# A change to a kernel

A Trainium2 kernel in raw Bass. Each change is traced through the code before it is run; then its result is given, and at the end why.

## The inputs

From the reference program:

~~~python
D_MODEL = 1024
BATCH = 1
SEQ = 256
DEPTH = 2
CHUNK = 64
N_A = DEPTH // 2
N_B = DEPTH - N_A
RET_HEADS = 4
RET_DK = D_MODEL // RET_HEADS
RET_DV = 2 * RET_DK
RET_V = RET_HEADS * RET_DV
MLA_HEADS = 8
QK_NOPE = 128
QK_ROPE = 64
V_HEAD = 128
Q_LORA = 256
KV_LORA = 128
Q_BLOCK = 128
N_EXPERTS = 16
N_GROUPS = 4
EXPERTS_PER_GROUP = N_EXPERTS // N_GROUPS
TOP_K = 2
D_EXPERT = 512
ROPE_THETA = 10000.0
EPS = 1e-6
kernel_name = "yoco_retention_mla_grouped_moe"
_drawn_inputs = setup_inputs
def setup_inputs(seed: int = 0) -> dict:
    key = jax.random.key(seed)
    ks = jax.random.split(key, 32)
    f32 = jnp.float32
    D = D_MODEL
    def nrm(k, shape, fan_in, mult=1.0):
        return jax.random.normal(k, shape, f32) * (mult * fan_in ** -0.5)
    def gain(k, shape):
        return 1.0 + 0.02 * jax.random.normal(k, shape, f32)
    offset = jax.random.randint(ks[2], (BATCH, 1), 0, 4096, dtype=jnp.int32)
    positions = offset + jnp.arange(SEQ, dtype=jnp.int32)[None, :]
    return {
        "x": jax.random.normal(ks[0], (BATCH, SEQ, D), f32),
        "c": jax.random.normal(ks[1], (BATCH, D), f32),
        "positions": positions,
        "w_mod": nrm(ks[3], (DEPTH, D, 6 * D), D, 0.5),
        "b_mod": 0.02 * jax.random.normal(ks[4], (DEPTH, 6 * D), f32),
        "norm_mix": gain(ks[5], (DEPTH, D)),
        "norm_ffn": gain(ks[6], (DEPTH, D)),
        "ret_w_in": nrm(ks[7], (N_A, D, 2 * D + 2 * RET_V), D),
        "ret_w_out": nrm(ks[8], (N_A, RET_V, D), RET_V),
        "w_mod_kv": nrm(ks[9], (D, 2 * D), D, 0.5),
        "b_mod_kv": 0.02 * jax.random.normal(ks[10], (2 * D,), f32),
        "norm_kv": gain(ks[11], (D,)),
        "mla_w_kv_a": nrm(ks[12], (D, KV_LORA + QK_ROPE), D),
        "mla_kv_norm": gain(ks[13], (KV_LORA,)),
        "mla_w_kv_b": nrm(ks[14], (KV_LORA, MLA_HEADS * (QK_NOPE + V_HEAD)), KV_LORA),
        "mla_w_q_a": nrm(ks[15], (N_B, D, Q_LORA), D),
        "mla_q_norm": gain(ks[16], (N_B, Q_LORA)),
        "mla_w_q_b": nrm(ks[17], (N_B, Q_LORA, MLA_HEADS * (QK_NOPE + QK_ROPE)), Q_LORA),
        "mla_w_o": nrm(ks[18], (N_B, MLA_HEADS * V_HEAD, D), MLA_HEADS * V_HEAD),
        "router_w": nrm(ks[19], (D, N_EXPERTS), D),
        "router_b": 0.01 * jax.random.normal(ks[20], (N_EXPERTS,), f32),
        "moe_w_gate": nrm(ks[21], (DEPTH, N_EXPERTS, D, D_EXPERT), D),
        "moe_w_up": nrm(ks[22], (DEPTH, N_EXPERTS, D, D_EXPERT), D),
        "moe_w_down": nrm(ks[23], (DEPTH, N_EXPERTS, D_EXPERT, D), D_EXPERT),
        "final_norm": gain(ks[24], (D,)),
    }
def setup_inputs(seed=0):
    import zlib
    import numpy as np
    out = dict(_drawn_inputs(seed))
    spreads = {}
    factors = {'b_mod_kv': 4.69,
     'norm_kv': 8.0,
     'mla_kv_norm': 8.0,
     'mla_q_norm': 8.0,
     'final_norm': 2.86}
    for name, (base, spread) in spreads.items():
        noise = np.random.default_rng([zlib.crc32(name.encode()), seed]).standard_normal(out[name].shape)
        drawn = base * np.exp(spread * noise) if base else spread * noise
        out[name] = __import__('jax').numpy.asarray(drawn.astype(out[name].dtype))
    for name, factor in factors.items():
        out[name] = (out[name] * factor).astype(out[name].dtype)
    return out
~~~

## The kernel

This version passes the check below. Parts that the changes do not touch are left out, as marked.

~~~python
from contextlib import ExitStack
import numpy as np
import concourse.bass as bass
from concourse import mybir
F32 = mybir.dt.float32
I32 = mybir.dt.int32
ALU = mybir.AluOpType
ACT = mybir.ActivationFunctionType
AX = mybir.AxisListType
P = 128
D = 1024
KT = D // P
SEQ = 256
TT = SEQ // P
# ... lines 15 to 17 left out
HALF = ROPE // 2
QL, KVL = 256, 128
# ... lines 20 to 26 left out
RING = 6
C_IDENT = 0
C_TRI = C_IDENT + P
C_ONES = C_TRI + P
# ... lines 31 to 57 left out
MODV = [(0, 0), (0, 1), (0, 2), (0, 3), (0, 4), (0, 5), (2, 0), (2, 1)] + [(1, i) for i in range(6)]
FIRST_MOD = 4
N_MOD = 2 * len(MODV)
MOD_COL = {0: 0, 1: 48, 2: 96}
GATES = {(0, 2): 0, (0, 5): 1, (1, 2): 2, (1, 5): 3}
ROWV = [v for v in MODV[FIRST_MOD // 2:] if v not in GATES]
# ... lines 64 to 87 stand in the diff
N_RET = len(STREAM)
OUTSIDE = 4
ARENA = 11520
MOE_AT = [N_RET, N_RET + 6 * PAIRS - OUTSIDE + 6]
MLA_AT = N_RET + 6 * PAIRS - OUTSIDE
MLA_ITEMS = ["kva", "qa", "kvb", "qb", "wo0", "wo1"]
AT = {item: i for i, item in enumerate(STREAM)}
AT.update({(name, 0): MLA_AT + i for i, name in enumerate(MLA_ITEMS)})
def build_kernel(nc, t, out):
    with ExitStack() as ctx:
        def sb(name, shape, dt=F32):
            return ctx.enter_context(nc.sbuf_tensor(name, shape, dt))
        def sem(name):
            return ctx.enter_context(nc.semaphore(name))
        ring = sb("ring", [P, RING, 4096])
        h = sb("h", [P, TT, D])
        y = sb("y", [P, TT, D])
        xnT = sb("xnT", [P, KT, SEQ])
        acc = sb("acc", [P, TT, D])
        gate = sb("gate", [P, 4, D])
        part = sb("part", [P, 2, D])
        cst = sb("cst", [P, C_ALL])
# ... lines 110 to 115 stand in the diff
        modc = sb("modc", [P, 112])
        scale = sb("scale", [P, 5, KT])
        wr = sb("wr", [P, KT, 32])
        br = sb("br", [P, NE])
        stat = sb("stat", [P, 32])
        msq, var, root, rstd = stat[:, 0:4], stat[:, 4:8], stat[:, 8:12], stat[:, 12:16]
# ... lines 122 to 145 left out
        trig = take(1024).rearrange("p (w f s) -> p w f s", w=2, f=2)
# ... lines 147 to 166 left out
        ang, turns, rem, crem = (qT[:, 2 * i:2 * i + 2, :] for i in range(4))
# ... lines 168 to 198 left out
        bank = [ctx.enter_context(nc.psum_tensor(f"bank{i}", [P, 512], F32)) for i in range(8)]
        mla_bank = bank[4:] + bank[:4]
        att_bank = [mla_bank[7], mla_bank[0], mla_bank[5]]
        ident = cst[:, C_IDENT:C_IDENT + P]
        tri = cst[:, C_TRI:C_TRI + P]
        ones = cst[:, C_ONES:C_ONES + P]
        slots0 = cst[:, C_SLOT:C_SLOT + SLOTS]
        def tok(tt):
            return slice(tt * P, (tt + 1) * P)
        def slot(i):
            return ring[:, i % RING, :]
        kr_w = slot(MLA_AT)[:, 2048:4096].rearrange("p (f k n) -> p f k n", f=2, k=KT)
        qr_w = slot(MLA_AT + 3)[:, 3072:4096].rearrange("p (f k n) -> p f k n", f=2, k=2)
        landed = [[sem(f"landed{f}_{i}") for i in range(RING)] for f in range(2)]
# ... lines 213 to 220 stand in the diff
        squares, meansq, roots, y_ready = (sem(n) for n in ("squares", "meansq", "roots", "y_ready"))
        y_turned, xn_dve, xn_act = sem("y_turned"), sem("xn_dve"), sem("xn_act")
        scales_ready, rows_copied, vecs_turned, vecs_ready = (
            sem(n) for n in ("scales_ready", "rows_copied", "vecs_turned", "vecs_ready"))
        mod_step, mod_sum, mod_folded, mod_stored = (
            sem(n) for n in ("mod_step", "mod_sum", "mod_folded", "mod_stored"))
        win_done, rope_mult, rope_done, v_copied, g_silu = (
            sem(n) for n in ("win_done", "rope_mult", "rope_done", "v_copied", "g_silu"))
        ret_scores, inner_ready, o_done, o_var, o_root, o_norm, yh_ready, yh_turned, yT_copied = (
            sem(n) for n in ("ret_scores", "inner_ready", "o_done", "o_var", "o_root", "o_norm",
                             "yh_ready", "yh_turned", "yT_copied"))
        mix_done, h_prod, h_ready = sem("mix_done"), sem("h_prod"), sem("h_ready")
        logits, sig_ready, chosen_ready, ranked, bounds_ready = (
            sem(n) for n in ("logits", "sig_ready", "chosen_ready", "ranked", "bounds_ready"))
        stored = sem("stored")
        cpad_cleared, mod_parts = sem("cpad_cleared"), sem("mod_parts")
        wr_cleared, logit_parts, parts_copied = sem("wr_cleared"), sem("logit_parts"), sem("parts_copied")
        rope_w = sem("rope_w")
        ck_raw, kr_raw, qa_raw, lat_sq, lat_ms, lat_root, lat_norm, lat_turned, ckT_ready, qaT_ready = (
            sem(n) for n in ("ck_raw", "kr_raw", "qa_raw", "lat_sq", "lat_ms", "lat_root", "lat_norm",
                             "lat_turned", "ckT_ready", "qaT_ready"))
        kv_done, kv_act, kv_dve, qb_done, qb_act, qb_dve, kr_mult, kr_ready, qr_mult, qr_ready = (
            sem(n) for n in ("kv_done", "kv_act", "kv_dve", "qb_done", "qb_act", "qb_dve", "kr_mult",
                             "kr_ready", "qr_mult", "qr_ready"))
        att_masked, att_top = sem("att_masked"), sem("att_top")
        att_score, att_max, att_exp, att_prob, prob_turned, probT_ready, att_o, oT_ready = (
            sem(n) for n in ("att_score", "att_max", "att_exp", "att_prob", "prob_turned",
# ... lines 248 to 251 left out
        moe = [{n: sem(f"{n}{l}") for n in MOE} for l in range(2)]
        class Count:
            def __init__(self, s):
                self.s, self.n = s, 0
            def step(self, eng, ins):
                self.n += 1
                ins.then_inc(self.s, 1)
                eng.wait_ge(self.s, self.n)
        block = ctx.enter_context(nc.Block())
        @block.sync
        def _(sp):
            def source(kind, n):
# ... lines 264 to 273 stand in the diff
                    return t["mla_w_kv_a"].rearrange("(p k) n -> p k n", p=P)
                if kind == "qa":
                    return t["mla_w_q_a"][0].rearrange("(p k) n -> p k n", p=P)
                if kind == "kvb":
                    return t["mla_w_kv_b"].rearrange("(k p) n -> p k n", p=P)
                if kind == "qb":
                    return t["mla_w_q_b"][0].rearrange("(k p) n -> p k n", p=P)
                n = int(kind[2])
                return t["mla_w_o"][0, n * 512:(n + 1) * 512, :].rearrange("(k p) n -> p k n", p=P)
            def load(i, src, halves=(0, 1)):
                if len(src.shape) == 4:
                    dst = slot(i).rearrange("p (a k n) -> p a k n", a=2, k=2)
                    for f in halves:
                        sp.dma_start(dst[:, f], src[:, f]).then_inc(landed[f][i % RING], 16)
                    return
                k, n = src.shape[1], src.shape[2]
                dst = slot(i)[:, 0:k * n].rearrange("p (k n) -> p k n", k=k)
                for f in halves:
                    ks, ns = slice(0, k), slice(f * n // 2, (f + 1) * n // 2)
                    if k > 1:
                        ks, ns = slice(f * k // 2, (f + 1) * k // 2), slice(0, n)
                    sp.dma_start(dst[:, ks, ns], src[:, ks, ns]).then_inc(landed[f][i % RING], 16)
# ... lines 296 to 301 left out
            def released(i):
                kind, n = STREAM[i] if i < N_RET else (MLA_ITEMS[i - MLA_AT], 0)
                s, v = {"mod": (mod_sum, n + 1), "win": (win_done, 2 * n + 2), "wout": (wo_used, n + 1),
                        "kva": (kr_raw, 1), "qa": (qa_raw, 1), "kvb": (kv_done, 8), "qb": (qb_done, 6),
                        "wo0": (wo_used, 4), "wo1": (mix_done, 8)}[kind]
                if (kind, n) == ("wout", 3):
                    s, v = mix_done, 4
# ... lines 309 to 320 stand in the diff
                for j in range(4):
                    released(base - RING + j)
                    load(base + j, matrix(l, 0, j))
                if l == 0:
                    sp.wait_ge(o_done, 2 * RH)
                else:
                    sp.wait_ge(att_o, MH)
                sp.dma_start(down0.rearrange("p (a k) n -> p a k n", a=2), matrix(l, 0, 4)).then_inc(spare_in[0], 16)
                last = matrix(l, 0, 5)
                sp.dma_start(down1[0], last[:, 0]).then_inc(spare_in[1], 16)
# ... lines 331 to 333 left out
                sp.wait_ge(h_ready, 4 * l + 4)
                sp.dma_start(down1[1], last[:, 1]).then_inc(spare_in[1], 16)
                sp.wait_ge(bounds_ready, l + 1)
                def reload(i, pair, begun):
                    for f in range(2):
                        sp.wait_ge((S["gate_half"], S["gate_done"])[f], begun)
# ... lines 340 to 402 left out
        def _(pe):
            def arrived(i, extra=None, halves=(0, 1)):
                v = 16 * (i // RING + 1)
                for f in halves:
                    pe.wait_ge(landed[f][i % RING], v if extra is None else extra * 16 + v)
            def keep_warm(n, b):
                for _ in range(n):
                    pe.matmul(bank[b][:], ones, cst[:, 0:512], start=True, stop=True)
            def turn_y(n):
                for tt in range(TT):
                    pe.wait_ge(y_ready, 2 * n + tt + 1)
                    for b in range(4):
                        for f in range(2):
                            k = 2 * b + f
                            ins = pe.transpose(bank[4 + b][:, f * SEQ + tt * P:f * SEQ + (tt + 1) * P],
                                               y[:, tt, k * P:(k + 1) * P], ident)
                        if tt == TT - 1:
                            ins.then_inc(y_turned, 1)
            pe.wait_ge(cst_in, 16)
            pe.wait_ge(small_in, 16 * 3)
# ... lines 423 to 445 stand in the diff
                    pe.wait_ge(mod_stored, MOD_STORED[(v, n)] - 1)
                pe.matmul(bank[5][:], ones, part[:, v % 2, n * 512:(n + 1) * 512], start=True, stop=True).then_inc(mod_folded, 1)
            def mod_gather(m):
                v, half = divmod(m, 2)
                if half == 0:
                    if MODV[v - 1] in GATES and 2 * (v - 1) >= FIRST_MOD:
                        gate_sum(v - 1, 1)
                    return
                pe.wait_ge(mod_sum, m + 1)
                if MODV[v] in GATES:
                    gate_sum(v, 0)
                    return
                row = ROWV.index(MODV[v])
                at = C_ROW + P - 1 - row
                for g in range(2):
# ... lines 461 to 479 stand in the diff
                    pe.wait_ge(yT_copied, 2 * hd + g)
                for j in range(2):
                    for tt in range(TT):
# ... lines 483 to 500 stand in the diff
                    pe.wait_ge(o_norm, 2 * hd)
                if r < 4:
                    for b in range(2):
                        for f in range(2):
                            c = (2 * b + f) * P
                            for k in range(KT):
                                ins = pe.matmul(pair[b][:, f * SEQ:(f + 1) * SEQ], w[:, k, c:c + P], xnT[:, k, :],
                                                start=(k == 0), stop=(k == KT - 1))
                        ins.then_inc(win_done, 1)
                else:
                    for tt in range(TT):
# ... lines 512 to 514 left out
                        ins.then_inc(win_done, 1)
                if r >= 4 and r % 2 == 0:
# ... lines 517 to 520 left out
                        pe.wait_ge(inner_ready, 2 * hd)
                    for f in range(2):
                        pe.matmul(bank[6][:, 0:SEQ], kT[:, 2 * hd + f, 0:P], qT[:, 2 * hd + f, :],
                                  start=(f == 0), stop=(f == 1))
                    for f in range(2):
# ... lines 526 to 534 stand in the diff
                    turn_head(hd - 1, 1)
                if r >= 4 and r % 2 == 1:
                    pe.wait_ge(g_silu, 2 * hd + 2)
                    pe.wait_ge(v_copied, 2 * hd + 2)
                    pe.wait_ge(inner_ready, 2 * hd + 2)
# ... lines 540 to 844 left out
        def _(act):
            A = act.activation
            act.dma_start(cst[:, 0:C_DECAY], t["constants"][:, 0:C_DECAY]).then_inc(cst_in, 16)
            act.dma_start(rows[13:15, :], t["norm_mix"]).then_inc(small_in, 16)
            act.dma_start(posi, t["positions"].to_broadcast([P, SEQ])).then_inc(pos_in, 16)
            act.dma_start(late[0:2, :], t["b_mod_kv"].rearrange("(r c) -> r c", c=D)).then_inc(gains_in, 16)
            act.dma_start(late[2:4, :], t["norm_ffn"]).then_inc(gains_in, 16)
            act.dma_start(late[4:5, :], t["norm_kv"].unsqueeze(0)).then_inc(gains_in, 16)
            act.dma_start(gains[0:1, :], t["mla_kv_norm"].rearrange("(r c) -> r c", c=P)).then_inc(gains_in, 16)
            act.dma_start(gains[1:3, :], t["mla_q_norm"].rearrange("l (r c) -> (l r) c", c=P)).then_inc(gains_in, 16)
            def late_loads():
                act.dma_start(cst[:, C_DECAY:C_ALL], t["constants"][:, C_DECAY:C_ALL]).then_inc(decay_in, 16)
                act.wait_ge(wr_cleared, 1)
                act.dma_start(wr[:, :, 0:NE], t["router_w"].rearrange("(p k) n -> p k n", p=P)).then_inc(router_in, 16)
                act.dma_start(br[:], t["router_b"].unsqueeze(0).to_broadcast([P, NE])).then_inc(router_in, 16)
                for i, (l, g) in enumerate(((0, 2), (0, 5), (1, 2), (1, 5))):
                    act.dma_start(gate[:, i, :], t["b_mod"][l:l + 1, g * D:(g + 1) * D].to_broadcast([P, D])).then_inc(gb_in, 16)
            def squares_of(n):
                if n == 2 or n == 4:
                    l = n // 2 - 1
# ... lines 865 to 871 stand in the diff
                        act.wait_ge(moe[l]["h_added"], total * 4 + 3 + tt)
                    A(y[:, tt, :], h[:, tt, :], ACT.Square, accum_out=msq[:, tt:tt + 1]).then_inc(squares, 1)
                    act.wait_ge(meansq, 2 * n + tt + 1)
                    A(root[:, tt:tt + 1], var[:, tt:tt + 1], ACT.Sqrt).then_inc(roots, 1)
            def modulate(n, dst, which, shift):
                for b in (1, 3):
                    act.wait_ge(y_turned, 4 * n + b + 1)
                    for f in range(2):
                        k = 2 * b + f
                        A(dst[:, k, :], bank[4 + b][:, f * SEQ:(f + 1) * SEQ], ACT.Identity,
                          bias=modc[:, shift + k:shift + k + 1],
                          scale=scale[:, which, k:k + 1]).then_inc(xn_act, 1)
# ... lines 884 to 901 stand in the diff
                    for tt in range(TT):
                        act.wait_ge(win_done, 2 * r + tt + 1)
                        if hd >= 2:
                            act.wait_ge(o_done, 2 * (hd - 1))
                        A(vh[:, hd % 2, tt, :], bank[tt][:], ACT.Copy).then_inc(v_copied, 1)
                    if hd:
                        copy_head(hd - 1, 0)
                if r >= 4 and r % 2 == 1:
                    for tt in range(TT):
                        act.wait_ge(win_done, 2 * r + tt + 1)
# ... lines 912 to 917 left out
                if r >= 4 and r % 2 == 1:
                    act.wait_ge(o_var, hd + 1)
                    A(root[:, 0:2], var[:, 0:2], ACT.Sqrt).then_inc(o_root, 1)
# ... lines 921 to 924 left out
            def experts(l):
# ... lines 926 to 932 left out
                with act.Fori(0, PAIRS) as pair:
                    begin = act.value_load(bounds[l][0:1, bass.ds(pair, 1)], min_val=0, max_val=ROUNDS * PAIRS)
                    end = act.value_load(bounds[l][0:1, bass.ds(pair + 1, 1)], min_val=1, max_val=ROUNDS * PAIRS)
                    with act.Fori(begin, end) as u:
                        act.wait_ge(S["gathered"], u * 2 + 2)
                        for j in range(4):
                            k = 4 + j
                            ins = A(xgT[:, k, :], bank[5][:, tok(j)], ACT.Identity,
                                    bias=modc[:, MOD_COL[l] + 24 + k:MOD_COL[l] + 25 + k],
                                    scale=scale[:, 1 + 2 * l, k:k + 1])
# ... lines 943 to 987 left out
            def head_out(hd):
                act.wait_ge(att_o, hd + 1)
                A(oT[:, hd, :], mla_bank[3 + hd % 2][:, 0:SEQ], ACT.Copy).then_inc(oT_ready, 1)
# ... lines 991 to 1001 left out
        def _(dve):
            own = Count(dstep)
            def inverse_rms(n, tt):
                one = slice(tt, tt + 1)
                dve.wait_ge(squares, 2 * n + tt + 1)
                dve.tensor_scalar(var[:, one], msq[:, one], 1.0 / D, EPS, ALU.mult, ALU.add).then_inc(meansq, 1)
                dve.wait_ge(roots, 2 * n + tt + 1)
                own.step(dve, dve.reciprocal(rstd[:, one], root[:, one]))
# ... lines 1010 to 1017 stand in the diff
                    for f in range(2):
                        k = 2 * b + f
                        dve.tensor_scalar(dst[:, k, :], bank[4 + b][:, f * SEQ:(f + 1) * SEQ], scale[:, which, k:k + 1],
                                          modc[:, shift + k:shift + k + 1], ALU.mult, ALU.add).then_inc(xn_dve, 1)
            own.step(dve, dve.memset(zeros[:], 0.0))
# ... lines 1023 to 1028 stand in the diff
            own.step(dve, dve.tensor_scalar(ang[:, 1, :], posf, cst[:, C_FREQ + 1:C_FREQ + 2], None, ALU.mult))
            nearest = 12582912.0
            own.step(dve, dve.tensor_scalar(turns, ang, float(1 / (2 * np.pi)), nearest, ALU.mult, ALU.add))
            own.step(dve, dve.tensor_scalar(turns, turns, nearest, None, ALU.subtract))
            first = 6.28125
            second = float(np.float32(round((2 * np.pi - first) * 2 ** 22) / 2 ** 22))
            third = float(2 * np.pi - first - second)
# ... lines 1036 to 1038 left out
            dve.tensor_scalar(rem, rem, -3.1415925, 3.1415925, ALU.max, ALU.min).then_inc(angles_ready, 1)
            dve.wait_ge(angles_ready, 1)
            own.step(dve, dve.scalar_tensor_tensor(crem, rem, -1.0, rem, ALU.mult, ALU.max))
            dve.tensor_scalar(crem, crem, -1.0, float(np.pi / 2), ALU.mult, ALU.add).then_inc(angles_ready, 1)
            steps = Count(mod_step)
            def mod_main(m):
                v, half = divmod(m, 2)
# ... lines 1046 to 1057 stand in the diff
                    dve.wait_ge(mod_folded, FOLDED_ALL[v - 2])
                for k in range(4):
                    c = cpad[:, 4 * half + k, 0:1]
                    if half == 0 and k == 0:
                        ins = dve.tensor_scalar(o, w[:, k, :], c, None, ALU.mult)
                    else:
                        ins = dve.scalar_tensor_tensor(o, w[:, k, :], c, o, ALU.mult, ALU.add)
                    if half == 0 or k < 3:
                        steps.step(dve, ins)
                if half == 0:
                    dve.sem_inc(mod_sum, 1)
                else:
                    ins.then_inc(mod_sum, 1)
            def gate_store(v, n):
                dve.wait_ge(mod_folded, FOLDED[(v, n)])
                dve.wait_ge(gb_in, 16 * 4)
                o = gate[:, GATES[MODV[v]], n * 512:(n + 1) * 512]
                dve.tensor_tensor(o, bank[5][:], o, ALU.add).then_inc(mod_stored, 1)
            def mod_store(m):
                v, half = divmod(m, 2)
                if half == 0:
                    if MODV[v - 1] in GATES:
# ... lines 1080 to 1106 stand in the diff
                    mod_main(m)
                if r < 4:
                    for b in range(2):
                        n = 2 * r + b
                        dve.wait_ge(win_done, n + 1)
# ... lines 1112 to 1118 stand in the diff
                        ins.then_inc(rope_mult, 1)
                if r >= 4 and r % 2 == 0:
                    dec = cst[:, C_DECAY + hd * SEQ:C_DECAY + (hd + 1) * SEQ]
                    dve.wait_ge(ret_scores, hd + 1)
                    dve.wait_ge(decay_in, 16)
                    dve.tensor_tensor(inner[:, 0:SEQ], bank[6][:, 0:SEQ], dec, ALU.mult).then_inc(inner_ready, 1)
                    dve.tensor_tensor(inner[:, SEQ:SEQ + P], bank[6][:, SEQ:SEQ + P], dec[:, 0:P], ALU.mult).then_inc(inner_ready, 1)
                for m in ROUND_MODS[r]:
                    mod_store(m)
                if r >= 4 and r % 2 == 1:
# ... lines 1129 to 1132 left out
                    dve.tensor_scalar(var[:, 0:2], mv[:, :, 1], EPS, None, ALU.add).then_inc(o_var, 1)
# ... lines 1134 to 1150 left out
            for w, b in VECS:
                c = MOD_COL[w] + KT * b
                n = ROWV.index((w, b))
                src = bank[6][:, 0:64].rearrange("p (k r) -> p r k", k=KT)[:, n:n + 2]
                bias = (gcol[:, :, 0:2] if w == 2 else cols[:, :, 1 + 6 * w + b:3 + 6 * w + b]).rearrange("p k v -> p v k")
# ... lines 1156 to 1339 left out
        def _(pool):
# ... lines 1341 to 1359 left out
            for f in range(2):
                src = kva[:, :, KVL + f * HALF:KVL + (f + 1) * HALF]
# ... lines 1362 to 1396 left out
~~~

## The check

Each version is built for the chip and then run in the instruction-level simulator with its race detector on. The run must end, and the outputs must be finite and agree with the reference within bounds. A version can fail by a data race, a semaphore race, a deadlock, NaN or inf, wrong values, a read of memory that it has not written, or a refusal by the build. The simulator fills memory that was never written with NaN and refuses most reads of bytes that still belong to an earlier tile.

## Change 1, to the kernel above

~~~diff
--- before.py
+++ after.py
@@ -64,24 +64,30 @@
 VECS = [(0, 3), (2, 0), (1, 0), (1, 3)]
 FOLDED = {}
 for _v, _w in enumerate(MODV):
-    for _half in range(2 if _w in GATES else 1):
+    for _half in range(2 if _w in GATES or 2 * _v < FIRST_MOD else 1):
         FOLDED[(_v, _half)] = len(FOLDED) + 1
 MOD_STORED = {}
 for _v, _w in enumerate(MODV):
-    for _half in range(2 if _w in GATES else 0 if 2 * _v >= FIRST_MOD else 1):
+    for _half in range(2 if _w in GATES or 2 * _v < FIRST_MOD else 0):
         MOD_STORED[(_v, _half)] = len(MOD_STORED) + 1
 FOLDED_ALL = [max(n for (w, _), n in FOLDED.items() if w == v) for v in range(len(MODV))]
 LAST_ROW = max(v for v in range(len(MODV)) if MODV[v] not in GATES)
 N_ROWS, N_LATE = 15, 5
 WIN = [0, 2, 1, 3] + [b for h in range(RH) for b in (4 + h, 8 + h)]
-STREAM = [("mod", m) for m in range(FIRST_MOD)]
-MODS_PER_ROUND = (0, 1, 1, 2, 2, 2, 2, 2, 2, 2, 2, 2)
+EARLY = 3
+STREAM = [("mod", 0), ("mod", 1), ("win", 0), ("win", 1), ("win", 2), ("mod", 2), ("mod", 3)]
+MODS_PER_ROUND = (0, 0, 1, 3, 2, 2, 2, 2, 2, 2, 2, 2)
 ROUND_MODS = []
 _m = FIRST_MOD
 for _r in range(12):
     ROUND_MODS.append(list(range(_m, _m + MODS_PER_ROUND[_r])))
     _m += len(ROUND_MODS[-1])
-    STREAM += [("win", _r)] + [("mod", m) for m in ROUND_MODS[-1]]
+    if _r >= EARLY:
+        STREAM.append(("win", _r))
+    if _r > EARLY:
+        STREAM += [("mod", m) for m in ROUND_MODS[-1]]
+    elif _r == EARLY:
+        STREAM += [("mod", m) for m in range(FIRST_MOD, _m)]
 LAST_MODS = list(range(_m, N_MOD))
 STREAM += [("wout", i) for i in range(3)] + [("mod", m) for m in LAST_MODS[:3]] + [("wout", 3)]
 STREAM += [("mod", m) for m in LAST_MODS[3:]]
@@ -110,6 +116,7 @@
         rows, late = acc[0:N_ROWS, 0, :], acc[0:N_LATE, 1, :]
         gains = sb("gains", [3, P])
         cols = sb("cols", [P, KT, N_ROWS])
+        cols_n = sb("cols_n", [P, KT, N_ROWS])
         gcol = sb("gcol", [P, KT, N_LATE])
         lat_gain = sb("lat_gain", [P, 3])
         cpad = sb("cpad", [P, KT, 32])
@@ -213,8 +220,10 @@
         spare_in = [sem(f"spare_in{i}") for i in range(2)]
         wo_used = sem("wo_used")
         gains_in, gains_turned, gcol_copied = (sem(n) for n in ("gains_in", "gains_turned", "gcol_copied"))
-        small_in, x_in, pos_in, cst_in, decay_in, gb_in, fn_in, router_in = (
-            sem(n) for n in ("small_in", "x_in", "pos_in", "cst_in", "decay_in", "gb_in", "fn_in", "router_in"))
+        x_in = [sem(f"x_in{i}") for i in range(TT)]
+        small_in, pos_in, cst_in, decay_in, gb_in, fn_in, router_in = (
+            sem(n) for n in ("small_in", "pos_in", "cst_in", "decay_in", "gb_in", "fn_in", "router_in"))
+        raw_dve, raw_act = sem("raw_dve"), sem("raw_act")
         rows_turned, cols_copied, c_silu = (sem(n) for n in ("rows_turned", "cols_copied", "c_silu"))
         angles_ready, trig_ready = sem("angles_ready"), sem("trig_ready")
         dstep = sem("dstep")
@@ -264,10 +273,13 @@
                 if kind == "mod":
                     m, b = MODV[n // 2]
                     w = t["w_mod_kv"] if m == 2 else t["w_mod"][m]
+                    if n < FIRST_MOD:
+                        c = (1 - n % 2) * D + (n // 2) * 512
+                        return w[:, c:c + 512].rearrange("(p k) n -> p k n", p=P)
                     return w[:, b * D:(b + 1) * D].rearrange("(p k) n -> p k n", p=P)[:, 4 * (n % 2):4 * (n % 2) + 4, :]
                 if kind == "win":
                     b = WIN[n]
-                    return t["ret_w_in"][0, :, b * 512:(b + 1) * 512].rearrange("(p k) n -> p k n", p=P)
+                    return t["ret_w_in"][0, :, b * 512:(b + 1) * 512].rearrange("(k p) n -> p k n", p=P)
                 if kind == "wout":
                     return t["ret_w_out"][0, n * 512:(n + 1) * 512, :].rearrange("(p k) n -> p k n", p=P)
                 if kind == "kva":
@@ -309,12 +321,24 @@
                 sp.wait_ge(s, v)
             sp.dma_start(rows[0:1, :], t["c"]).then_inc(small_in, 16)
             sp.dma_start(rows[1:13, :], t["b_mod"].rearrange("l (r c) -> (l r) c", c=D)).then_inc(small_in, 16)
-            for i, (kind, n) in enumerate(STREAM):
-                if i >= RING:
-                    released(i - RING)
+            for tt in range(TT):
+                sp.dma_start(h[:, tt, :], t["x"][0, tok(tt), :]).then_inc(x_in[tt], 16)
+            def first(kind, n, halves=(0, 1)):
+                load(AT[(kind, n)], source(kind, n), halves)
+            first("mod", 0)
+            first("mod", 1)
+            first("win", 0, (0,))
+            first("win", 1, (0,))
+            first("mod", 2)
+            released(0)
+            first("mod", 3)
+            first("win", 2, (0,))
+            for r in range(EARLY):
+                first("win", r, (1,))
+            for i in range(AT[("win", EARLY)], N_RET):
+                kind, n = STREAM[i]
+                released(i - RING)
                 load(i, source(kind, n))
-                if i == 1:
-                    sp.dma_start(h[:], t["x"].rearrange("b (t p) d -> p (b t) d", p=P)).then_inc(x_in, 16)
             for l in range(2):
                 S = moe[l]
                 base = MOE_AT[l]
@@ -423,23 +447,27 @@
             for k in range(KT):
                 ins = pe.transpose(bank[4][:, k * N_ROWS:(k + 1) * N_ROWS], rows[:, k::KT], ident[0:N_ROWS, 0:N_ROWS])
             ins.then_inc(rows_turned, 1)
+            for k in range(KT, 2 * KT):
+                ins = pe.transpose(bank[4][:, k * N_ROWS:(k + 1) * N_ROWS], rows[:, (k - KT) * P:(k - KT + 1) * P], ident[0:N_ROWS, 0:N_ROWS])
+            ins.then_inc(rows_turned, 1)
+            pe.wait_ge(gains_in, 16 * 5)
+            for k in range(KT):
+                pe.transpose(bank[5][:, k * N_LATE:(k + 1) * N_LATE], late[:, k::KT], ident[0:N_LATE, 0:N_LATE])
+            pe.transpose(bank[5][:, KT * N_LATE:KT * N_LATE + 3], gains[:], ident[0:3, 0:3]).then_inc(gains_turned, 1)
             def mod_parts_of(m):
-                v, half = divmod(m, 2)
                 i = AT[("mod", m)]
-                w = slot(i).rearrange("p (k n) -> p k n", k=4)
+                w = slot(i).rearrange("p (k n) -> p k n", k=KT)
                 arrived(i)
-                if m == 0:
-                    pe.wait_ge(c_silu, 1)
-                for k in range(4):
-                    for n in range(2):
-                        ins = pe.matmul(bank[2 * v + n][32 * k:32 * k + 32, :], cpad[:, 4 * half + k, :],
-                                        w[:, k, n * 512:(n + 1) * 512], start=(half == 0), stop=(half == 1))
+                for k in range(KT):
+                    g = 32 * (k % 4)
+                    ins = pe.matmul(bank[4 + m][g:g + 32, :], cpad[:, k, :], w[:, k, :], start=(k < 4), stop=(k >= 4))
                 ins.then_inc(mod_parts, 1)
-            def mod_fold(v):
-                pe.wait_ge(mod_sum, 2 * v + 2)
-                for k in range(KT):
-                    ins = pe.matmul(bank[1][:, v * KT + k:v * KT + k + 1], part[:, v, k::KT],
-                                    ones[:, 0:1], start=True, stop=True)
+            def mod_fold(m):
+                pe.wait_ge(mod_sum, m + 1)
+                v, f = divmod(m, 2)
+                for j in range(4):
+                    o = bank[6 if v == 0 else 4][:, 4 * f + j:4 * f + j + 1]
+                    ins = pe.matmul(o, part[:, v, f * 512 + j * P:f * 512 + (j + 1) * P], ones[:, 0:1], start=True, stop=True)
                 ins.then_inc(mod_folded, 1)
             def gate_sum(v, n):
                 if v > FIRST_MOD // 2 or n:
@@ -461,19 +489,46 @@
                     ins = pe.matmul(bank[4][32 * g:32 * g + 32, :], cst[:, at:at + 32], part[:, v % 2, g * 512:(g + 1) * 512],
                                     start=(row == 0), stop=(v == LAST_ROW))
                 ins.then_inc(mod_folded, 1)
+            keep_warm(3, 7)
+            for tt in range(TT):
+                pe.wait_ge(y_ready, tt + 1)
+                for k in range(KT):
+                    ins = pe.transpose(bank[k // 2][:, (k % 2) * SEQ + tt * P:(k % 2) * SEQ + (tt + 1) * P],
+                                       y[:, tt, k * P:(k + 1) * P], ident)
+                    if tt == TT - 1 and k % 2 == 1:
+                        ins.then_inc(y_turned, 1)
+            pe.wait_ge(cols_copied, 2)
+            pe.wait_ge(c_silu, 1)
             mod_parts_of(0)
+            mod_fold(0)
+            pe.wait_ge(gcol_copied, 2)
             mod_parts_of(1)
-            pe.wait_ge(cols_copied, 1)
-            turn_y(0)
-            mod_fold(0)
-            mod_parts_of(2)
-            pe.wait_ge(gains_in, 16 * 5)
-            for k in range(KT):
-                pe.transpose(bank[0][:, k * N_LATE:(k + 1) * N_LATE], late[:, k::KT], ident[0:N_LATE, 0:N_LATE])
-            pe.transpose(bank[0][:, KT * N_LATE:KT * N_LATE + 3], gains[:], ident[0:3, 0:3]).then_inc(gains_turned, 1)
-            mod_parts_of(3)
             mod_fold(1)
-            keep_warm(2, 2)
+            keep_warm(2, 7)
+            def early(r, b, half):
+                w = slot(AT[("win", r)]).rearrange("p (k n) -> p k n", k=KT)
+                o = bank[(0, 2, 6)[r] + b]
+                for f in range(2):
+                    c = (2 * b + f) * P
+                    for k in range(4 * half, 4 * half + 4):
+                        ins = pe.matmul(o[:, f * SEQ:(f + 1) * SEQ], w[:, k, c:c + P], xnT[:, k, :],
+                                        start=(k == 0), stop=(k == KT - 1))
+                return ins
+            pe.wait_ge(xn_dve, 2)
+            pe.wait_ge(xn_act, 2)
+            for r in range(EARLY):
+                arrived(AT[("win", r)], halves=(0,))
+                early(r, 0, 0)
+                if r == EARLY - 1:
+                    mod_fold(2)
+                    mod_fold(3)
+                early(r, 1, 0)
+            pe.wait_ge(xn_dve, 4)
+            pe.wait_ge(xn_act, 4)
+            for r in range(EARLY):
+                arrived(AT[("win", r)], halves=(1,))
+                for b in range(2):
+                    early(r, b, 1).then_inc(win_done, 1)
             def turn_head(hd, g):
                 pe.wait_ge(yh_ready, 2 * hd + 2)
                 if 2 * hd + g:
@@ -483,18 +538,16 @@
                         ins = pe.transpose(bank[7][:, (2 * j + tt) * P:(2 * j + tt + 1) * P],
                                            on[:, tt, (2 * g + j) * P:(2 * g + j + 1) * P], ident)
                 ins.then_inc(yh_turned, 1)
-            for r in range(12):
+            for m in [m for r in range(EARLY) for m in ROUND_MODS[r]]:
+                mod_gather(m)
+            for r in range(EARLY, 12):
                 i = AT[("win", r)]
                 w = slot(i).rearrange("p (k n) -> p k n", k=KT)
                 arrived(i)
                 hd = (r - 4) // 2
                 pair = (bank[0], bank[1]) if r % 2 == 0 else (bank[2], bank[3])
-                if r == 0:
-                    pe.wait_ge(gcol_copied, 2)
-                    pe.wait_ge(xn_dve, 4)
-                    pe.wait_ge(xn_act, 4)
-                elif 2 <= r < 6:
-                    pe.wait_ge(rope_mult, 2 * (r - 1))
+                if r < 6:
+                    pe.wait_ge(rope_mult, (4, 2, 8)[r - EARLY])
                 elif r >= 6 and r % 2 == 0:
                     pe.wait_ge(v_copied, 2 * hd)
                 elif r >= 6:
@@ -526,9 +579,6 @@
                         ins = pe.matmul(bank[6][:, SEQ:SEQ + P], kT[:, 2 * hd + f, P:SEQ], qT[:, 2 * hd + f, P:SEQ],
                                         start=(f == 0), stop=(f == 1))
                     ins.then_inc(ret_scores, 1)
-                if r == 0:
-                    pe.wait_ge(xn_dve, 4)
-                    pe.wait_ge(xn_act, 4)
                 for m in ROUND_MODS[r]:
                     mod_gather(m)
                 if r >= 4 and r % 2 == 0 and hd:
@@ -865,7 +915,7 @@
                     total = act.value_load(bounds[l][0:1, PAIRS:PAIRS + 1], min_val=PAIRS, max_val=ROUNDS * PAIRS)
                 for tt in range(TT):
                     if n == 0:
-                        act.wait_ge(x_in, 16)
+                        act.wait_ge(x_in[tt], 16)
                     elif n % 2:
                         act.wait_ge(h_ready, 2 * (n - 1) + 2 * (tt + 1))
                     else:
@@ -884,18 +934,28 @@
             act.wait_ge(cols_copied, 1)
             act.wait_ge(cpad_cleared, 1)
             A(cpad[:, :, 0], cols[:, :, 0], ACT.Silu).then_inc(c_silu, 1)
-            act.wait_ge(angles_ready, 2)
-            A(trig[:, :, 1, :], rem, ACT.Sin).then_inc(trig_ready, 1)
-            A(trig[:, :, 0, :], crem, ACT.Sin).then_inc(trig_ready, 1)
             squares_of(0)
-            late_loads()
             def copy_head(hd, g):
                 act.wait_ge(yh_turned, 2 * hd + g + 1)
                 k = 4 * hd + 2 * g
                 A(yTs[k // 8][:, k % 8:k % 8 + 2, :], bank[7][:].rearrange("p (k s) -> p k s", k=2),
                   ACT.Copy).then_inc(yT_copied, 1)
-            act.wait_ge(scales_ready, 1)
-            modulate(0, xnT, 0, MOD_COL[0])
+            def modulate_half(f):
+                act.wait_ge(scales_ready, f + 1)
+                act.wait_ge(mod_stored, 2 * f + 2)
+                act.wait_ge(raw_act, f + 1)
+                for k in (4 * f + 2, 4 * f + 3):
+                    A(xnT[:, k, :], xnT[:, k, :], ACT.Identity, bias=modc[:, k:k + 1],
+                      scale=scale[:, 0, k:k + 1]).then_inc(xn_act, 1)
+            for b in (1, 3):
+                act.wait_ge(y_turned, b + 1)
+                A(xnT[:, 2 * b:2 * b + 2, :].rearrange("p k s -> p (k s)"), bank[b][:], ACT.Copy).then_inc(raw_act, 1)
+            modulate_half(0)
+            act.wait_ge(angles_ready, 2)
+            A(trig[:, :, 1, :], rem, ACT.Sin).then_inc(trig_ready, 1)
+            A(trig[:, :, 0, :], crem, ACT.Sin).then_inc(trig_ready, 1)
+            modulate_half(1)
+            late_loads()
             for r in range(12):
                 hd = (r - 4) // 2
                 if r >= 4 and r % 2 == 0:
@@ -1010,8 +1070,10 @@
             def normed(n):
                 for tt in range(TT):
                     inverse_rms(n, tt)
-                    dve.tensor_scalar(y[:, tt, :].rearrange("p (k j) -> p j k", k=KT), h[:, tt, :].rearrange("p (j k) -> p j k", k=KT),
-                                      rstd[:, tt:tt + 1], None, ALU.mult).then_inc(y_ready, 1)
+                    o, a = y[:, tt, :], h[:, tt, :]
+                    if n:
+                        o, a = o.rearrange("p (k j) -> p j k", k=KT), a.rearrange("p (j k) -> p j k", k=KT)
+                    dve.tensor_scalar(o, a, rstd[:, tt:tt + 1], None, ALU.mult).then_inc(y_ready, 1)
             def modulate(n, dst, which, shift):
                 for b in (0, 2):
                     dve.wait_ge(y_turned, 4 * n + b + 1)
@@ -1023,6 +1085,43 @@
             own.step(dve, dve.memset(boundf[:], 0.0))
             dve.wait_ge(rows_turned, 1)
             dve.tensor_copy(cols[:].rearrange("p k v -> p (k v)"), bank[4][:, 0:KT * N_ROWS]).then_inc(cols_copied, 1)
+            dve.wait_ge(rows_turned, 2)
+            dve.tensor_copy(cols_n[:].rearrange("p k v -> p (k v)"), bank[4][:, KT * N_ROWS:2 * KT * N_ROWS]).then_inc(cols_copied, 1)
+            normed(0)
+            for f in range(2):
+                dve.wait_ge(y_turned, 2 * f + 1)
+                dve.tensor_copy(xnT[:, 4 * f:4 * f + 2, :].rearrange("p k s -> p (k s)"), bank[2 * f][:]).then_inc(raw_dve, 1)
+            dve.wait_ge(gains_turned, 1)
+            dve.tensor_copy(gcol[:].rearrange("p k v -> p (k v)"), bank[5][:, 0:KT * N_LATE]).then_inc(gcol_copied, 1)
+            dve.tensor_copy(lat_gain[:], bank[5][:, KT * N_LATE:KT * N_LATE + 3]).then_inc(gcol_copied, 1)
+            scale_steps = Count(scales_ready)
+            def scales(which, scol, gain):
+                scale_steps.step(dve, dve.scalar_tensor_tensor(scale[:, which, :], modc[:, scol:scol + 8], 1.0,
+                                                               gain, ALU.add, ALU.mult))
+            def first_store(m):
+                v, f = divmod(m, 2)
+                b = 1 - f
+                dve.wait_ge(mod_folded, m + 1)
+                dve.tensor_tensor(modc[:, KT * b + 4 * v:KT * b + 4 * v + 4], bank[6 if v == 0 else 4][:, 4 * f:4 * f + 4],
+                                  cols_n[:, 4 * v:4 * v + 4, 1 + b], ALU.add).then_inc(mod_stored, 1)
+            def first_scales(f):
+                k = slice(4 * f, 4 * f + 4)
+                dve.wait_ge(mod_stored, 2 * f + 1)
+                scale_steps.step(dve, dve.scalar_tensor_tensor(scale[:, 0, k], modc[:, KT + 4 * f:KT + 4 * f + 4], 1.0,
+                                                               cols_n[:, k, 13], ALU.add, ALU.mult))
+            def modulate_half(f):
+                dve.wait_ge(mod_stored, 2 * f + 2)
+                dve.wait_ge(raw_dve, f + 1)
+                for k in (4 * f, 4 * f + 1):
+                    dve.tensor_scalar(xnT[:, k, :], xnT[:, k, :], scale[:, 0, k:k + 1], modc[:, k:k + 1],
+                                      ALU.mult, ALU.add).then_inc(xn_dve, 1)
+            for m in range(2):
+                dve.wait_ge(mod_parts, m + 1)
+                dve.tensor_copy(part[:, 0, m * 512:(m + 1) * 512], bank[4 + m][:]).then_inc(mod_sum, 1)
+                first_store(m)
+                if m == 0:
+                    first_scales(0)
+            modulate_half(0)
             dve.wait_ge(pos_in, 16)
             own.step(dve, dve.tensor_copy(posf, posi))
             own.step(dve, dve.tensor_scalar(ang[:, 0, :], posf, cst[:, C_FREQ:C_FREQ + 1], None, ALU.mult))
@@ -1046,12 +1145,6 @@
                 i = AT[("mod", m)]
                 w = slot(i).rearrange("p (k n) -> p k n", k=4)
                 o = part[:, v % 2, :]
-                if m < FIRST_MOD:
-                    if half:
-                        dve.wait_ge(mod_parts, m + 1)
-                        for n in range(2):
-                            dve.tensor_copy(o[:, n * 512:(n + 1) * 512], bank[2 * v + n][:]).then_inc(mod_sum, 1)
-                    return
                 for f in range(2):
                     dve.wait_ge(landed[f][i % RING], 16 * (i // RING + 1))
                 if half == 0:
@@ -1080,27 +1173,24 @@
                         gate_store(v - 1, 1)
                 elif MODV[v] in GATES:
                     gate_store(v, 0)
-            def first_store(v):
-                w, b = MODV[v]
-                dve.wait_ge(mod_folded, v + 1)
-                dve.tensor_tensor(modc[:, KT * b:KT * b + KT], bank[1][:, v * KT:(v + 1) * KT], cols[:, :, 1 + b],
-                                  ALU.add).then_inc(mod_stored, 1)
-            scale_steps = Count(scales_ready)
-            def scales(which, scol, gain):
-                scale_steps.step(dve, dve.scalar_tensor_tensor(scale[:, which, :], modc[:, scol:scol + 8], 1.0,
-                                                               gain, ALU.add, ALU.mult))
-            dve.wait_ge(c_silu, 1)
-            mod_main(1)
-            normed(0)
-            first_store(0)
-            dve.wait_ge(gains_turned, 1)
-            dve.tensor_copy(gcol[:].rearrange("p k v -> p (k v)"), bank[0][:, 0:KT * N_LATE]).then_inc(gcol_copied, 1)
-            dve.tensor_copy(lat_gain[:], bank[0][:, KT * N_LATE:KT * N_LATE + 3]).then_inc(gcol_copied, 1)
-            mod_main(3)
-            first_store(1)
-            dve.wait_ge(mod_stored, 2)
-            scales(0, MOD_COL[0] + 8, cols[:, :, 13])
-            modulate(0, xnT, 0, MOD_COL[0])
+            for m in (2, 3):
+                i = AT[("mod", m)]
+                w = slot(i).rearrange("p (k n) -> p k n", k=KT)
+                o = part[:, 1, (m - 2) * 512:(m - 1) * 512]
+                for k in range(KT):
+                    if k % 4 == 0:
+                        dve.wait_ge(landed[k // 4][i % RING], 16 * (i // RING + 1))
+                    if k == 0:
+                        ins = dve.tensor_scalar(o, w[:, k, :], cpad[:, k, 0:1], None, ALU.mult)
+                    else:
+                        ins = dve.scalar_tensor_tensor(o, w[:, k, :], cpad[:, k, 0:1], o, ALU.mult, ALU.add)
+                    if k < KT - 1:
+                        steps.step(dve, ins)
+                ins.then_inc(mod_sum, 1)
+            first_store(2)
+            first_scales(1)
+            first_store(3)
+            modulate_half(1)
             for r in range(12):
                 hd = (r - 4) // 2
                 for m in ROUND_MODS[r]:
@@ -1112,7 +1202,7 @@
                         dve.wait_ge(trig_ready, 2)
                         if n:
                             dve.wait_ge(rope_done, n)
-                        src = bank[2 * (r % 2) + b][:].rearrange("p (f s) -> p f s", f=2)
+                        src = bank[(0, 2, 6, 2)[r] + b][:].rearrange("p (f s) -> p f s", f=2)
                         for i in range(2):
                             w = trig[:, 0, i:i + 1, :].to_broadcast([P, 2, SEQ])
                             ins = dve.tensor_tensor(prod[:, i, :].rearrange("p (f s) -> p f s", f=2), src, w, ALU.mult)
~~~

### Trace

1. The diff in order.
- FOLDED and MOD_STORED give two entries to each of vectors 0 and 1. STREAM is now mod0, mod1, win0, win1, win2, mod2, mod3, win3, then mods 4 onward. MODS_PER_ROUND changes.
- New SBUF `cols_n`; `x_in` becomes two semaphores; new `raw_dve`, `raw_act`.
- Sources of early mods are [1024, 512] column blocks; win rows become "(k p)".
- Sync queue: explicit first loads, halves loaded separately.
- PE: extra transposes of rows; gains transposes move to bank 5; mod parts in banks 4 and 5; folds in banks 6 and 4; raw y transposes in banks 0-3; win 0-2 split in halves over banks 0-3, 6, 7.
- ACT: raw copies, half modulates, trig and late loads later.
- DVE: matching copies, stores, scales, mods 2 and 3 by elementwise chain, rope sources.

2. Counts. FOLDED: v0 1,2; v1 3,4; v2 (0,2) is a gate: 5,6. There are four `mod_folded` increments from `mod_fold(0..3)`, and four `mod_stored` from `first_store`. These agree. The sum of MODS_PER_ROUND is 0+0+1+3+16=20, and before it was 0+1+1+2*9=20, so LAST_MODS is unchanged and N_RET is unchanged. The total loads stay equal.

3. Ring slots. mod0 0, mod1 1, win0 2, win1 3, win2 4, mod2 5, mod3 6 (slot 0), win3 7 (slot 1), mod4 8 (slot 2), mod5 9 (slot 3), mod6 10 (slot 4), mod7 11 (slot 5), win4 12 (slot 0). `released(0)` waits mod_sum 1, met by the DVE copy after mod_parts 1, so slot 0 is free for mod3. `released(1)` needs mod_sum 2; `released(2)` needs win_done 2; `released(3)` 4; `released(4)` 6; `released(5)` is mod2, mod_sum 3; `released(6)` mod_sum 4. Each matches its consumer.

4. Landed counts. mod2 in slot 5 expects 16 on both halves; mod3 expects 32. A half of win0 loads with k>1, so f=0 is k 0-3 and f=1 is k 4-7. `arrived(..., halves=(0,))` waits landed[0] only. For mod0, k=8, n=512 fits 4096 elements. Slot 0's landed[f] gets 32 only after mod3. The order of two DMAs on one semaphore is separated by released(0), whose chain includes the arrival of mod0.

5. Layout. n<4: c = (1 - n%2)*1024 + (n//2)*512. mod0 is scale columns 0-511, mod1 shift 0-511, mod2 scale 512-1023, mod3 shift 512-1023. Rows are "(p k)", and cpad[:, k, 0] from cols rows[:, k::KT] means c[8p+k]: consistent. PE: cpad[:, k, :] is [P, 32], output at partitions g..g+31, g=32*(k%4), column 0 nonzero; start for k<4, stop for k>=4. Each quadrant starts once, in its own zero region, as the Trainium skill's PSUM page gives (bank × quadrant). The four quadrants are all written, so the full-bank copy reads written bytes. Rows other than 32q are zero by the clear of cpad.

6. Fold. `part[:, v, f*512+j*128 ...]` as lhsT with ones gives the partition sum at column 4f+j: element j*128+p of block m=2v+f. Block m has v=m//2 as the feature half and f=0 scale, 1 shift. `first_store` puts it at modc[:, 8b+4v .. +4], b=1-f: f=0 goes to columns 8-11, scale. cols_n[:, 4v:4v+4, 1+b] is rows[1+b, k*128+p], b_mod row b. Shift is b=0, scale b=1: matches MODV. The layout becomes feature k*128+p, in line with win "(k p)" and y transposes of contiguous 128 columns of normalized h. norm row 13 is norm_mix[0]. Correct.

7. Are later users of modc 0-15 or of cols affected? `scale[:,0]` belongs to this modulate, and `scales` for other vectors uses cols or gcol. The other modulates keep `y` permuted for n>0. Closed.

8. PSUM at the start. Bank 4: rows transposes write 0-119, then 120-239 while DVE reads 0-119 after rows_turned 1. PE issues the second transposes immediately, while DVE `cols_copied` copy waits only `rows_turned` 1. Does anything hold the copy until the second batch ends? The lines are `dve.wait_ge(rows_turned, 1)`, then `dve.tensor_copy(cols..., bank[4][:, 0:KT*N_ROWS]).then_inc(cols_copied, 1)`. PE between the two `then_inc(rows_turned, 1)` has no wait. So PE writes bank 4, all partitions, while DVE reads bank 4, all partitions. The skill's PSUM page says two engines on the same bank × quadrant at once is a PSUM_COLLISION, disjoint columns included. PE's eight further transposes run straight after the eighth; DVE may be late because of its memsets, yet nothing orders them. The check names a bank conflict among races. Whether the simulator's detector flags by bank or by bytes is the remaining matter; the bytes are disjoint (0-119 against 120-239).

9. Does the passing code contain such an overlap? In `turn_y`, bank 4+b transposes for tt=0 and 1 precede the single increment, so no. In retention, `ret_scores` increments after both bank 6 products, while `inner_ready` is awaited before reuse. In the passing code `mod_fold(0)` writes bank 1 columns 0-7 and `mod_fold(1)` writes columns 8-15 of the same bank, while DVE `first_store(0)` reads bank 1. There `mod_fold(1)` waits mod_sum 4, which comes from `mod_main(3)`, after `first_store(0)` was issued; `first_store(0)` starts before and the later copies wait on DVE's own queue, in FIFO. That old code thus held an order. The same care is absent at rows_turned.

10. The remaining banks. Bank 5: gains transposes, then mod_parts_of(1) waits gcol_copied 2. Bank 4: mod_parts_of(0) waits cols_copied 2. Bank 6: fold 0 writes columns 0-3, fold 1 writes 4-7 after mod_sum 2, with first_store(0) earlier on DVE's queue. Fold 2 writes bank 4 columns 0-3 after mod_sum 3; bank 4's part copy is before that. Fold 3 waits only mod_sum 4, and DVE issues both chains before first_store(2), so folds 2 and 3 may overlap: first_store(2) waits `mod_folded` 3 and then reads bank 4 columns 0-3, while PE runs fold 3 into bank 4 columns 4-7. That is a second same-bank pair with no order.

11. Bank 6 and win2. early(2,0,0) writes bank 6 after xn_dve 2, which follows first_store(1) on DVE in order and through mod_stored 2. Bank 7: keep_warm only, then win2. Banks 0-3: win0 and win1 write after xn_dve 2 and xn_act 2. Bank 2 is read by raw_dve 2, issued on DVE before that; bank 3 is the ACT raw copy b=3, issued before modulate_half(0) on ACT. Both are earlier in FIFO queues whose later increments are awaited. Closed.

12. Deadlock. PE needs xn 2, then win halves, then mod_sum 3 and 4 from DVE, which need mod2 and mod3 landed, after released(0). DVE then waits folded 3 and 4. ACT trig waits angles_ready 2, issued by DVE after its first half. win3 waits rope_mult 4 for banks 2/3 (win1), win4 2 for banks 0/1, win5 8. Rope 8 needs win3, already issued. Mods 4 to 7 of rounds 2 and 3: PE `mod_gather(4)` needs mod_sum 5, which DVE does at r=2 after rope of r=0,1: no cycle. gate_sum(2,0) writes bank 5, read earlier by the mod1 part copy. In round 2 bank 6 is read by rope at r=2, and gather 4 uses bank 5. Closed.

13. Ranking. Nothing else breaks the values. The two same-bank overlaps at rows_turned and at folds 2 and 3 are real on every printed line, the first being nearly certain if DVE is ready. A detector that tracks banks stops at bank 4 during the start. The forecast is a data race on bank 4, with a pass left only if DVE is late or the overlap is judged by bytes.

Verdict before the run: it fails with a data race (chance of passing: 36 in 100).

### Result

The version failed with a data race.

~~~text
PsumBankConflict: PSUM bank conflict (core 0): DVE READ(bank4) and the earlier PE WRITE(bank4) both use PSUM bank 4, partitions 0-31, and nothing orders them: the earlier instruction is PE instruction #16 and engine DVE is only synchronized with PE instructions through #8.
Prior Instruction I-564 :  PE Matmult out=[dt.float32@bank4_set+225:[[512, 128], [1, 15]]] in=[dt.float32@cst_set:[[1761, 15], [1, 15]], dt.float32@acc_set+896:[[2048, 15], [1, 128]]] start_tensor_calc=True stop_tensor_calc=True is_transpose=True tile_size=(32, 128) tile_position=(0, 0)  update:S[rows_turned]++1
Current Instruction I-3236 : DVE TensorCopy wait:S[rows_turned]>=1 out=[dt.float32@cols_set:[[120, 128], [1, 120]]] in=[dt.float32@bank4_set:[[512, 128], [1, 120]]]  update:S[cols_copied]++1
~~~

## Trying a fix

Step 8 found it: PE #16, a second-batch transpose, and the DVE copy waiting `rows_turned`>=1, covering PE through #8, share bank 4. The copy needs count 2. Step 10's fold 3 needs `first_store(2)` to wait for 4. `early` also clears an open group's written-bits.

~~~diff
--- before.py
+++ after.py
@@ -513,5 +513,5 @@
                     for k in range(4 * half, 4 * half + 4):
                         ins = pe.matmul(o[:, f * SEQ:(f + 1) * SEQ], w[:, k, c:c + P], xnT[:, k, :],
-                                        start=(k == 0), stop=(k == KT - 1))
+                                        start=(f == 0 and k == 0), stop=(f == 1 and k == KT - 1))
                 return ins
             pe.wait_ge(xn_dve, 2)
@@ -1084,7 +1084,6 @@
             own.step(dve, dve.memset(zeros[:], 0.0))
             own.step(dve, dve.memset(boundf[:], 0.0))
-            dve.wait_ge(rows_turned, 1)
+            dve.wait_ge(rows_turned, 2)
             dve.tensor_copy(cols[:].rearrange("p k v -> p (k v)"), bank[4][:, 0:KT * N_ROWS]).then_inc(cols_copied, 1)
-            dve.wait_ge(rows_turned, 2)
             dve.tensor_copy(cols_n[:].rearrange("p k v -> p (k v)"), bank[4][:, KT * N_ROWS:2 * KT * N_ROWS]).then_inc(cols_copied, 1)
             normed(0)
@@ -1102,5 +1101,5 @@
                 v, f = divmod(m, 2)
                 b = 1 - f
-                dve.wait_ge(mod_folded, m + 1)
+                dve.wait_ge(mod_folded, 4 if m >= 2 else m + 1)
                 dve.tensor_tensor(modc[:, KT * b + 4 * v:KT * b + 4 * v + 4], bank[6 if v == 0 else 4][:, 4 * f:4 * f + 4],
                                   cols_n[:, 4 * v:4 * v + 4, 1 + b], ALU.add).then_inc(mod_stored, 1)
~~~

Both row batches finish before either copy, and both folds before `first_store(2)`; neither PE wait depends on those DVE instructions, so no cycle arises. In `early` the second start would clear the first half's bits, as the Trainium skill's PSUM page gives, so its sum would be overwritten; one start per bank cures that. Risks are the simulator's handling of the shared stop and the shifted `scales_ready` counts in left-out lines. Chance of passing: 77 in 100.

The patched version passed the check.

The run confirms that the patched version passes; it was not run on a chip. Raising the first wait to `rows_turned` 2 cures the bank 4 fault with order. It gives up the overlap of the `cols` copy with the second transpose batch, and `first_store(2)` now waits for fold 3. No run tested the fold and start-flag hunks alone, so neither is proven. The forecast's `scales_ready` risk is a guess about left-out lines.

## Why change 1 failed

The rule, from the message and the Trainium skill's PSUM page, goes by bank and quadrant rather than by bytes, so disjoint columns do not separate two engines. Before the change PE made one batch of transposes there, its increment came after the last of them, and PE next wrote that bank in `turn_y(0)`, behind `cols_copied` 1.

On a chip the overlap would do harm: that page gives a collision error and wrong data for the reader. Whether the two instructions meet in time there was not run.

The trace in hindsight. The forecast was right. Step 8 decided it by finding the exact pair. The result settles its doubt about banks or bytes: disjoint bytes are refused. Its sentence "The check names a bank conflict among races" is false: the printed check names a data race and a semaphore race, and the bank conflict appears only in the message.

Step 12, "`mod_gather(4)` needs mod_sum 5", is false. With m = 4, half is 0 and `MODV[1]` is no gate, so it returns without waiting; `mod_gather(5)` waits `mod_sum` 6. "gather 4 uses bank 5" fails likewise. "mod2 and mod3 landed, after released(0)" holds for mod3 only; mod2 is loaded before it.

Step 13, "Nothing else breaks the values", is false. In `early`, f=1's `start=(k == 0)` clears the bank's bits, so f=0's k=4 overwrites its sum of k 0-3. The patched version's `start=(f == 0 and k == 0)` removes this; the wrong values were not run.

Step 13's "with a pass left only if DVE is late" is false too: the message names PE #16 as the earlier instruction, and a DVE copy that comes after it is refused all the same because nothing orders the two.

Step 10's "so folds 2 and 3 may overlap" names the wrong pair, as both folds are PE work. The pair that the step then describes, `first_store(2)` reading bank 4 while fold 3 writes it, is real in code and was not run by itself; the patched version orders it by a wait for `mod_folded` 4.

To carry over. When PE work is added to a PSUM bank behind an increment that lets DVE read that bank, check that PE waits for the read, that the read waits for the added work, or that the work uses another bank or other quadrants of it, even for disjoint columns. When two accumulation groups in one bank are split into interleaved halves, check whose start flag clears whose bits.
